# A change to a kernel

A Trainium2 kernel in raw Bass. Each change is traced through the code before it is run; then its result is given, and at the end why.

## The inputs

From the reference program:

~~~python
D_MODEL = 2048
BATCH = 1
SEQ = 512
DEPTH = 1
D_MIX = D_MODEL
NSA_HEADS = 8
NSA_KV_HEADS = 2
NSA_GROUP = NSA_HEADS // NSA_KV_HEADS
NSA_HEAD_DIM = 128
NSA_WIDTH = NSA_HEADS * NSA_HEAD_DIM
NSA_KV_WIDTH = NSA_KV_HEADS * NSA_HEAD_DIM
CMP_BLOCK = 32
CMP_STRIDE = 16
SLC_BLOCK = 64
SLC_TOP_N = 16
WINDOW = 512
SLC_QBLK = 64
WIN_QBLK = 128
RWKV_WIDTH = D_MIX - NSA_WIDTH
RWKV_HEAD_DIM = 64
RWKV_HEADS = RWKV_WIDTH // RWKV_HEAD_DIM
DECAY_LORA = 64
AAA_LORA = 64
SHIFT_COLS = 3 * RWKV_WIDTH + DECAY_LORA + AAA_LORA
NUM_BUCKETS = 32
MAX_DISTANCE = 1024
NORM_EPS = 1e-6
RWKV_GN_EPS = 64e-5
COL_Q = NSA_WIDTH
COL_KV = 6 * NSA_KV_WIDTH
COL_GATE = 3 * NSA_HEADS
COL_ZA = NSA_WIDTH
COL_ZB = RWKV_WIDTH
IN_COLS = COL_Q + COL_KV + COL_GATE + COL_ZA + SHIFT_COLS + COL_ZB
DEPTH_2 = 2
CHUNK = 64
Q_BLOCK = 128
N_MIXERS = 2
EPS = 1e-6
A_HEADS = 16
A_NOPE = 128
A_ROPE = 64
A_QK = A_NOPE + A_ROPE
A_V = 128
A_Q_LORA = 512
A_KV_LORA = 512
A_WIDTH = A_HEADS * A_V
def setup_inputs(seed=0):
    out = dict(first_inputs(seed))
    for name, value in second_inputs(seed + 1).items():
        if name != "x":
            out[name + "_2"] = value
    return out
def setup_inputs(seed=0):
    import zlib
    import numpy as np
    out = dict(_drawn_inputs(seed))
    spreads = {}
    factors = {'cmp_pos_k': 8.0,
     'rwkv_ln_b': 3.672,
     'a_norm_2': 8.0,
     'a_q_norm_2': 8.0,
     'a_kv_norm_2': 8.0,
     'a_q_gain_2': 8.0,
     'a_k_gain_2': 8.0,
     'b_norm_2': 4.89,
     'b_q_gain_2': 8.0,
     'b_k_gain_2': 8.0,
     'b_lambda_q2_2': 36.07,
     'b_lambda_k2_2': 9.693,
     'b_subln_2': 178.058,
     'b_lambda_q1_2': 2.824,
     'b_lambda_k1_2': 5.071}
    for name, (base, spread) in spreads.items():
        noise = np.random.default_rng([zlib.crc32(name.encode()), seed]).standard_normal(out[name].shape)
        drawn = base * np.exp(spread * noise) if base else spread * noise
        out[name] = __import__('jax').numpy.asarray(drawn.astype(out[name].dtype))
    for name, factor in factors.items():
        out[name] = (out[name] * factor).astype(out[name].dtype)
    return out
~~~

## The kernel

This version passes the check below. Parts that the changes do not touch are left out, as marked.

~~~python
from contextlib import ExitStack, contextmanager
import numpy as np
import concourse.bass as bass
from concourse import mybir
F32 = mybir.dt.float32
F32R = mybir.dt.float32r
I32 = mybir.dt.int32
ALU = mybir.AluOpType
ACT = mybir.ActivationFunctionType
AX = mybir.AxisListType.X
P = 128
T = 512
# ... lines 13 to 33 left out
AH, AV = 16, 128
# ... lines 35 to 37 left out
BH = 8
# ... lines 39 to 47 left out
    at, out = 0, {}
# ... lines 49 to 52 left out
def constants():
# ... lines 54 to 57 left out
        at, w = cols[name]
# ... lines 59 to 63 left out
    swap = np.zeros((P, P))
# ... lines 65 to 101 left out
        at = base
# ... lines 103 to 118 left out
def aligned(nc):
    return (nc.sbuf_base + 31) // 32 * 32
class Kernel:
    def __init__(self, nc, ctx, dram):
        self.nc, self.ctx, self.d = nc, ctx, dram
        cc, nconst = const_cols()
        at = [aligned(nc)]
# ... lines 126 to 133 left out
        self.XHT, self.XLT = ([x[:, c, :] for c in range(KT)] for x in (self.XH, self.XL))
        at.append(aligned(nc))
# ... lines 136 to 148 stand in the diff
        self.MIXD = [nc.dram_tensor(f"mixed_scratch_{x}", [KT, P, T], F32).ap() for x in ("hi", "lo")]
# ... lines 150 to 166 left out
    def sb(self, name, shape, dt=F32):
        return self.ctx.enter_context(self.nc.sbuf_tensor(name, shape, dt))
    def sem(self, name):
        if self.scoped is None:
            return self.ctx.enter_context(self.nc.semaphore(name))
        self.scoped.append(self.nc.alloc_semaphore(name=name))
# ... lines 173 to 181 left out
        at, n = self.cc[name]
# ... lines 183 to 186 left out
        at, out = 0, []
# ... lines 188 to 194 left out
def f32(ap):
    return ap.bitcast(F32)
# ... lines 197 to 203 left out
        at = 0
# ... lines 205 to 220 left out
def start(k, st, res_out):
    nc, d, B, C = k.nc, k.d, k.PSB, k.c
    _, xa, tm, dg, ra, cols = k.arena(8 * T, TB * D, 4 * T, TB * P, 2 * P, 16)
    X = xa.rearrange("p (b n) -> p b n", n=D)
    TM = [tm[:, j * T:(j + 1) * T] for j in range(4)]
# ... lines 226 to 250 left out
    with nc.Block() as block:
# ... lines 252 to 292 left out
                nc.tensor.matmul(RSB[:, b * P:(b + 1) * P], C("ones"), DG[:, b, :], start=True, stop=True).then_inc(spread, 1)
# ... lines 294 to 306 left out
        def _(act):
            A = nc.scalar.activation
            def copy(n):
                b, g = by_act[n]
                to, frm = block_of(b, g)
                act.wait_ge(turned, 4 * b + g + 1)
                A(to, frm, ACT.Copy).then_inc(a_copied, 1)
# ... lines 314 to 335 left out
        def _(dve):
# ... lines 337 to 342 left out
            def scale(c):
                if c >= 4:
                    if c % 2:
                        dve.wait_ge(low_v, c // 2 - 1)
                    else:
                        dve.wait_ge(low_p, c // 2 - 1)
                V.scalar_tensor_tensor(out=TM[c % 4], in0=k.RES[:, c, :], scalar=k.prm("pre_g", c), in1=RSB[:, :], op0=ALU.mult, op1=ALU.mult).then_inc(scaled, 1)
# ... lines 350 to 384 left out
    def add(self, w, c0, k0, nk, width=P):
# ... lines 386 to 389 left out
        self.units.append((parts, nk, sum(width for _, width in parts), self.filled[n % 4]))
# ... lines 391 to 397 left out
        _, nk, width, _ = self.units[n]
# ... lines 399 to 404 left out
        at = 0
# ... lines 406 to 408 left out
    def split_high(self, act, n):
        if n >= len(self.units):
            return
        act.wait_ge(self.s_in[n % 4], self.units[n][3])
        if n >= 4:
            self.used(act, n - 4)
        self.nc.scalar.activation(self.shaped(self.high, n), self.shaped(self.raw, n), ACT.Copy).then_inc(self.s_high, 1)
# ... lines 416 to 420 left out
    def matmuls(self, pe, n, bank, xh, xl, k0, start, stop, part=None):
        _, nk, width, _ = self.units[n]
        if part != 1:
            pe.wait_ge(self.s_low, n + 1)
        mm = self.nc.tensor.matmul
# ... lines 426 to 436 left out
        mm = self.nc.tensor.matmul
# ... lines 438 to 451 left out
        mm = self.nc.tensor.matmul
# ... lines 453 to 459 left out
    def tokens(self, pe, n, bank, blocks, xh, xl, k0, start=True, stop=True):
        _, nk, width, _ = self.units[n]
        pe.wait_ge(self.s_low, n + 1)
        mm = self.nc.tensor.matmul
# ... lines 464 to 491 left out
        for _, _, c0 in order[0:2]:
# ... lines 493 to 497 left out
class Room:
    def __init__(self, k, at):
        self.at = [0, 0, at]
        self.flat = [k.STG[:, :, :].rearrange("p a t -> p (a t)"), k.RES[:, :, :].rearrange("p a t -> p (a t)"), k.AR]
        self.size = [2 * T, KT * T, ARENA]
    def take(self, n):
        for j in range(3):
            if self.at[j] + n <= self.size[j]:
                self.at[j] += n
                return self.flat[j][:, self.at[j] - n:self.at[j]]
        assert False, (n, self.at)
    def tiles(self, n, t=T):
        return self.take(n * t).rearrange("p (a t) -> p a t", t=t)
# ... lines 511 to 514 left out
def nsa(k, st, tiles, ntile, res_out):
    nc, d = k.nc, k.d
    B, C = k.PSB, k.c
# ... lines 518 to 522 left out
    VTF = room.take(4 * TB * HD)
    VT = VTF.rearrange("p (r g b d) -> p r g b d", r=2, g=NKV, b=TB)
    FB = VTF[:, 0:T + P]
# ... lines 526 to 528 left out
    Z, EV, S = room.tiles(2), room.tiles(2), room.tiles(3)
    PTC, TM = room.take(T), room.take(T)
# ... lines 531 to 572 left out
    with nc.Block() as block:
# ... lines 574 to 758 left out
        def _(act):
# ... lines 760 to 780 left out
            def copy(n):
                br, tb = br_tb(n)
                act.wait_ge(s_tr, n + 1)
                if n % 4 == 0 and n >= NI:
                    act.wait_ge(s_pv, n // 4 - 2)
                if br == 2:
                    w = wid(n)
                    A(PTC[0:w, tb * P:(tb + 1) * P], B[2 + n % 2][0:w, 0:P], ACT.Copy).then_inc(s_pt, 1)
                else:
                    A(PT[br][:, 0:tb + 1, tb * P:(tb + 1) * P], B[2 + n % 2][:, 0:(tb + 1) * P].rearrange("p (b t) -> p b t", t=P), ACT.Copy).then_inc(s_pt, 1)
# ... lines 791 to 824 left out
        def _(dve):
# ... lines 826 to 910 left out
            def scale(n):
                h, (br, tb), w, j = n // NI, br_tb(n), wid(n), n % 3
                dve.wait_ge(s_exp, n + 1)
                TS(MX[:, 12 + j:13 + j], MX[:, 8 + j:9 + j], 1e-30, None, ALU.max).then_inc(s_sum, 1)
                dve.wait_ge(s_sum, n + 1)
                V.reciprocal(MX[:, 16 + j:17 + j], MX[:, 12 + j:13 + j]).then_inc(s_rec, 1)
                dve.wait_ge(s_rec, n + 1)
                gc = (1, 2, 0)[br] * NH + h
                TTn(MX[:, 20 + j:21 + j], MX[:, 16 + j:17 + j], G[:, tb, gc:gc + 1], ALU.mult).then_inc(s_gate, 1)
                dve.wait_ge(s_gate, n + 1)
                TS(S[:, j, 0:w], S[:, j, 0:w], MX[:, 20 + j:21 + j], None, ALU.mult).then_inc(s_p, 1)
            def output(h):
                dve.wait_ge(s_pv, 3 * h + 3)
                dve.wait_ge(evac_d, where[ZA0 + h] + 1)
                if h:
                    dve.wait_ge(s_xl, h)
                TTn(TM, B[4 + h % 2][:, :], Z[:, h % 2, :], ALU.mult).then_inc(s_out, 1)
# ... lines 928 to 961 left out
class Marks:
    def __init__(self, k, tag, **order):
        self.order = {e: {n: j + 1 for j, n in enumerate(names)} for e, names in order.items()}
        self.sem = {e: k.sem(f"{tag}_{e}") for e in order}
        self.n = {e: len(names) for e, names in order.items()}
        self.next = dict.fromkeys(order, 0)
    def wait(self, eng, i, *steps):
        for s in steps if i >= 0 else ():
            e, name = s.split(".")
            eng.wait_ge(self.sem[e], i * self.n[e] + self.order[e][name])
    def did(self, instruction, e, name):
        assert self.order[e][name] == self.next[e] % self.n[e] + 1, (e, name, self.next[e] % self.n[e])
        self.next[e] += 1
        instruction.then_inc(self.sem[e], 1)
def rwkv(k, st, tiles, first, OU):
    nc, d = k.nc, k.d
    room = Room(k, 8 * T)
    take = room.take
# ... lines 980 to 985 left out
    AR = k.STG
# ... lines 987 to 997 left out
    SQ = take(T)
# ... lines 999 to 1008 left out
    NL = len(LEVELS)
    C, B = k.c, k.PSB
    DECAY = -float(np.exp(-0.5))
    HC = NCH // 2
    heads, halves, levels = range(2), range(2), range(1, NL)
    A_, B_, K_, V_ = 1, 2, 3, 4
    N = Marks(k, "rwkvp",
              pe=["zw", "za", "ss", "rk", "tV", "tB", "tK", "tA", "bs"],
              act=["sgw", "sqk", "sga", "root", "rb", "ew", "ewi", "ewp", "am", "tokV", "tokB", "tokK", "tokA"],
              dve=["z0", "dr", "mr", "dk", "mk", "dv", "mv", "nmax", "nrec", "scan", "lp", "kn", "ba", "bt", "kp", "kt", "at", "rt", "bo", "wc", "bon"])
    G = Marks(k, "rwkvg", pe=["g0", "g1", "g2", "g3", "lm"], dve=["gb0", "gb1", "gb2", "gb3", "t0a", "tt0a", "t0b"])
    S = Marks(k, "rwkvs",
              pool=[f"lot{l}" for l in levels],
              pe=[f"{x}{h}{l}" for l in levels[:-1] for x in "xt" for h in halves] + ["uv"] + [f"{x}{h}{NL - 1}" for x in "xt" for h in halves] + ["pt0", "pt1", "gt0", "h0", "gt1", "h1", "q", "y"] + [f"s{c}" for c in range(1, NCH - 1)] + ["yf"],
              act=[f"xc{h}{l}" for l in levels for h in halves] + ["uvc", "ptc0", "ptc1"],
              dve=[f"ta{h}{l}" for l in levels for h in halves] + ["gti", "hb", "qt"] + [f"su{c}" for c in range(1, NCH - 1)])
# ... lines 1025 to 1049 left out
    def blk(b):
        return slice(b * P, (b + 1) * P)
# ... lines 1052 to 1059 left out
    with nc.Block() as block:
# ... lines 1061 to 1389 left out
        def _(act):
# ... lines 1391 to 1441 left out
            def out_squares(i):
                E.wait(act, i, "pe.cen")
                E.wait(act, i - 1, "pe.vt")
                if 1 <= i <= NPAIR - KEPT:
                    act.wait_ge(o_spill, 32 * i)
                E.did(A(SQ, B[7][:, :], ACT.Square), "act", "sqy")
                E.did(A(Y, B[7][:, :], ACT.Copy), "act", "yc")
# ... lines 1449 to 1780 left out
class Angles:
# ... lines 1782 to 1784 left out
        self.PF, self.CF, self.ANG, self.KF = t[0:4]
# ... lines 1786 to 1789 left out
        self.DM, self.COS, self.SIN = k.angles()
# ... lines 1791 to 1801 left out
        V = self.k.nc.vector
# ... lines 1803 to 1812 left out
    def turns(self, dve, shift):
        V, ANG, KF, KI = self.k.nc.vector, self.ANG, self.KF, self.KI
# ... lines 1815 to 1826 left out
    def wrap(self, dve, out):
        V, ANG, KF = self.k.nc.vector, self.ANG, self.KF
# ... lines 1829 to 1843 left out
def mixed_out(k, st, OU, angles):
    nc = k.nc
    Y = k.AR[:, 8 * T:24 * T].rearrange("p (c t) -> p c t", t=T)
    SQ, ACC = k.STG, k.AR[:, 30 * T:31 * T]
# ... lines 1848 to 1935 left out
def latent_units(st, w, wq, wkv, w_out):
    KU, QRU, QNU, VU, OU, AU = {}, {}, {}, {}, {}, {}
# ... lines 1938 to 1943 left out
    NP = AH // 2
# ... lines 1945 to 1961 left out
        QRU[i] = q_unit(i, AV, 64)
        QNU[i] = q_unit(i, 0, AV)
# ... lines 1964 to 1968 left out
def latent(k, st, units, res_out):
    nc, d = k.nc, k.d
    B, C = k.PSB, k.c
    heads, steps, halves = range(2), range(TB), range(2)
    NP = AH // 2
# ... lines 1974 to 1976 left out
    def take(n, w=0):
        o[w] += n
        assert o[w] <= ends[w], (w, o)
# ... lines 1980 to 1986 stand in the diff
    Z = [XA[:, 4:6, :], XA[:, 6:8, :]]
# ... lines 1988 to 1993 left out
    DM, COS, SIN = k.angles()
# ... lines 1995 to 2001 left out
    SQO, ACC = k.STG, KPR
    NHI = [k.XHT[c] for c in range(8)] + [k.XLT[c] for c in range(8)]
    NLO = [k.ARR[:, c, :] for c in range(KT)]
    SB, TBK, OB, FB, MB = B[0:2], B[2:4], B[4], B[5:7], B[7]
    OBK = (MB, FB[0], FB[1])
    AU, KU, QRU, QNU, VU, OU = units
# ... lines 2008 to 2016 stand in the diff
    for i in range(NP):
        st.by[KU[i]] = lambda eng, i=i: N.wait(eng, i, "pe.k1")
        st.by[QRU[i]] = lambda eng, i=i: N.wait(eng, i, "pe.qr")
        st.by[QNU[i]] = lambda eng, i=i: N.wait(eng, i, "pe.qn1")
        st.by[VU[i]] = lambda eng, i=i: V_.wait(eng, i, "pe.b")
    O = Marks(k, "mlao", pe=["v0", "v1"], dve=["o0", "o1", "lo"], act=["hi"])
    kp_q, kp_s, kp_m, kp_c, gk = (k.sem("kpe_" + x) for x in ("square", "step", "mul", "sums", "gains"))
    a_evac, a_sig, a_sq, a_sum, a_mean, a_root, a_rec, a_norm, a_hi, a_lo = (k.sem("lat_" + x) for x in (
        "evacuated", "sigmoid", "squares", "summed", "mean", "root", "recip", "normed", "hi", "lo"))
    ev_out = [k.sem(f"lat_stored{j}") for j in halves]
# ... lines 2027 to 2037 left out
    def blk(b):
        return slice(b * P, (b + 1) * P)
# ... lines 2040 to 2046 left out
    with nc.Block() as block:
# ... lines 2048 to 2121 left out
        def _(pe):
            mm = nc.tensor.matmul
# ... lines 2124 to 2130 stand in the diff
                N.did(st.features(pe, KU[i], FB[e][:, :], e * P, CH_, CL, 4), "pe", f"k{e}")
            def sums(src, at, n=1):
# ... lines 2133 to 2135 left out
            def key_sums(i, e):
                N.wait(pe, i, f"act.sk{e}")
                if e == 0:
                    N.wait(pe, i - 1, "dve.meanq")
# ... lines 2140 to 2149 left out
            def rotary(i):
                N.wait(pe, i, "dve.kr0")
# ... lines 2152 to 2164 stand in the diff
            def query_sums(i, e):
                N.wait(pe, i, f"act.sq{e}")
                last = sums(SQ[:, e, :], (2 + e) * TB)
                if e:
                    N.did(last, "pe", "qns")
            def value(i, j):
# ... lines 2171 to 2188 stand in the diff
            def turned(i, u):
                for e in heads:
# ... lines 2191 to 2241 left out
            def mean_square(c):
                pe.wait_ge(a_sq, c + 1)
                mm(SB[c // 4][:, :], C("ones"), SQ[:, c % 3, :], start=(c % 4 == 0), stop=(c % 4 == 3)).then_inc(a_sum, 1)
# ... lines 2245 to 2249 left out
            def rotary_key_swap():
                pe.wait_ge(kp_s, 1)
                mm(FB[0][:, :], C("swap"), KPR, start=True, stop=True).then_inc(kp_m, 1)
# ... lines 2253 to 2259 stand in the diff
                tile(t)
                for f in after.get(t, ()):
                    f()
            for i in range(NP):
# ... lines 2264 to 2283 left out
                if more:
                    for e in heads:
                        key_factors(q, e)
                scores(i, 3)
                if more:
                    rotary(q)
                else:
# ... lines 2291 to 2309 stand in the diff
                out_unit(n, 0, 0)
# ... lines 2311 to 2315 left out
            S.wait(pe, NP - 1, "dve.b31")
# ... lines 2317 to 2319 left out
        def _(act):
            A = nc.scalar.activation
# ... lines 2322 to 2335 stand in the diff
                N.did(A(RS[:, at:at + 2 * TB], RM[:, at:at + 2 * TB], ACT.Sqrt), "act", "root" + x)
# ... lines 2337 to 2346 left out
            def copy(i, u):
                if u == 0:
                    O.wait(act, i - 1, "pe.v1")
                if u == 2:
                    O.wait(act, i, "pe.v0")
                for e in heads:
                    R.wait(act, i, f"pe.t{u}{e}")
                    R.did(A(PT[:, e, :, blk(u % 2)], TBK[e][:, :].rearrange("p (b t) -> p b t", t=P), ACT.Copy), "act", f"c{u}{e}")
# ... lines 2355 to 2379 left out
            def split_ahead(x):
                for c in range(4 * x, 4 * x + 4):
                    act.wait_ge(a_norm, c + 1)
                    A(CH_[c], RAW[:, c, :], ACT.Copy).then_inc(a_hi, 1)
            def rotary_key_square():
                act.wait_ge(a_evac, KPE_TILE + 1)
                act.wait_ge(a_sum, 8)
                A(SQ[:, 2, :], KPR, ACT.Square).then_inc(kp_q, 1)
            def square_and_high(n):
                act.wait_ge(h_add, n + 1)
                A(k.XHT[n], k.RES[:, n, :], ACT.Copy, scale=k.prm("a_norm", n)).then_inc(h_hi, 1)
                if n >= 2:
                    act.wait_ge(h_stat, n - 1)
# ... lines 2393 to 2399 stand in the diff
                if n == 13:
                    for h in halves:
# ... lines 2402 to 2418 left out
            for i in range(NP):
# ... lines 2420 to 2436 left out
                copy(i, 1)
                value_copy(i, 1)
# ... lines 2439 to 2451 stand in the diff
                if more:
                    root(q, "q")
            high(NP - 1)
            last = UT + 4 * NP + 3
            for n in range(KT):
# ... lines 2457 to 2462 left out
                A(SQO[:, n % 2, :], RT[n % 6], ACT.Square).then_inc(o_sq, 1)
# ... lines 2464 to 2469 stand in the diff
                    nc.gpsimd.tensor_copy(ACC, SQO[:, 0, :]).then_inc(o_acc, 1)
# ... lines 2471 to 2474 left out
        def _(dve):
            V = nc.vector
            TTn, STT, TS = V.tensor_tensor, V.scalar_tensor_tensor, V.tensor_scalar
            def do(name, ins):
# ... lines 2479 to 2490 stand in the diff
                do("meank", STT(out=RM[:, 0:2 * TB].rearrange("p (e b) -> p e b", e=2), in0=MB[:, 0:2 * TB].rearrange("p (e b) -> p e b", e=2), scalar=1.0 / QK, in1=kpc, op0=ALU.mult, op1=ALU.add))
            def key_diagonals(i):
                N.wait(dve, i, "act.rootk")
                do("reck", V.reciprocal(RS[:, 0:2 * TB], RS[:, 0:2 * TB]))
                N.wait(dve, i, "dve.reck")
                for e in heads:
                    r = RS[:, e * TB:(e + 1) * TB].unsqueeze(2).broadcast_to([P, TB, P])
                    do(f"dg{e}", TTn(SQ[:, e, :].rearrange("p (b t) -> p b t", t=P), C("ident").unsqueeze(1).broadcast_to([P, TB, P]), r, ALU.mult))
# ... lines 2499 to 2505 stand in the diff
                N.wait(dve, i, "pe.qr")
                S.wait(dve, i - 2, "pe.s3")
# ... lines 2508 to 2518 stand in the diff
                N.wait(dve, i, "dve.meanr")
                do("meanq", STT(out=RM[:, 2 * TB:4 * TB].rearrange("p (e b) -> p e b", e=2), in0=MB[:, 2 * TB:4 * TB].rearrange("p (e b) -> p e b", e=2), scalar=1.0 / QK, in1=RM[:, 4 * TB:6 * TB].rearrange("p (b e) -> p e b", e=2), op0=ALU.mult, op1=ALU.add))
                N.wait(dve, i, "act.rootq")
                do("recq", V.reciprocal(RS[:, 2 * TB:4 * TB], RS[:, 2 * TB:4 * TB]))
                N.wait(dve, i, "dve.recq")
                do("rq", TS(RQ[i % 2], RS[:, 2 * TB:4 * TB], QK ** -0.5, None, ALU.mult))
            def bias(i, u):
                S.wait(dve, i, f"pe.s{u}")
                N.wait(dve, i, "dve.rq")
# ... lines 2528 to 2538 left out
            def scale(i, u):
                for e in heads:
                    j = 2 * (u % 2) + e
                    x = S_[:, u % 2, e, :]
                    S.wait(dve, i, f"act.x{u}{e}")
                    R.did(V.reciprocal(MX[:, 8 + j:9 + j], MX[:, 4 + j:5 + j]), "dve", f"r{u}{e}")
                    R.wait(dve, i, f"dve.r{u}{e}")
                    R.did(TS(x, x, MX[:, 8 + j:9 + j], None, ALU.mult), "dve", f"p{u}{e}")
            def output(i, j):
                O.wait(dve, i, f"pe.v{j}")
                if j == 0:
                    dve.wait_ge(z_in[i % 2], 16 * (i // 2) + 16)
                z = Z[i % 2][:, :, half(j)]
                O.did(TTn(z, OB[:, :].rearrange("p (e q) -> p e q", e=2), z, ALU.mult), "dve", f"o{j}")
# ... lines 2553 to 2653 left out
            for i in range(NP):
# ... lines 2655 to 2678 left out
                if not more:
                    low(i - 1)
                bias(i, 3)
                if more:
# ... lines 2683 to 2692 stand in the diff
            output(NP - 1, 1)
            low(NP - 1)
            last = UT + 4 * NP + 3
            for n in range(KT):
# ... lines 2697 to 2719 left out
def layer3(k, st, units, carry):
    nc, d = k.nc, k.d
    B, C = k.PSB, k.c
    HALF = range(2)
    NS = 2 * TB
    XH, XL, ACC = carry
# ... lines 2726 to 2731 left out
    def take(n, w=0):
        o[w] += n
        assert o[w] <= ends[w], (w, o)
        return flat[w][:, o[w] - n:o[w]]
    def tiles(n, w=0):
        return take(n * T, w).rearrange("p (a t) -> p a t", t=T)
    QF, KF = tiles(2, 3), tiles(2, 3)
    QNH, QNL, KNH, KNL = ([k.RESR[:, 4 + 2 * n + c, :] for c in HALF] for n in range(4))
    OUTS = tiles(8, 3)
    S_ = take(4 * T, 3).rearrange("p (j c t) -> p j c t", c=2, t=T)
    TM = k.EXT[:, 0:2, :]
    DM, PT = tiles(TB), tiles(TB)
# ... lines 2744 to 2746 left out
        return x.rearrange("p (b n) -> p b n", b=2)
# ... lines 2748 to 2753 stand in the diff
    PQF, CQF = take(TB, 2), take(TB, 2)
# ... lines 2755 to 2758 left out
    PF, CF, ANG = PT[:, 2, :], PT[:, 3, :], TM[:, 0, :]
# ... lines 2760 to 2762 left out
    FB, SB, TBK, OB, MB = B[0:2], B[2:4], B[4], B[5:7], B[7]
# ... lines 2764 to 2768 left out
    p_scores, p_turned, p_values, p_osq, p_qsum, p_ksum, p_rk, p_v, p_lam, p_ot = (s("d_pe_" + x) for x in (
        "scores", "turned", "values", "out_sums", "q_sums", "k_sums", "key_factors", "v_tokens", "lambda", "out_turned"))
    v_bias, v_max, v_nmax, v_rec, v_pa, v_prob, v_evac, v_rqr, v_rqx, v_dg, v_key, v_osr, v_o, v_oz, v_lo, v_lam, v_gate, v_rs = (s("d_dve_" + x) for x in (
        "biased", "max", "scaled_max", "recips", "first", "probs", "evacuated", "q_recip", "q_factor", "diag", "keys", "out_recip", "out", "out_gated", "out_low", "lambda", "gated", "norm"))
    a_kroot, a_exp, a_pt, a_sq, a_root, a_rs, a_sig, a_os, a_oroot, a_hi, a_lam, a_oc = (s("d_act_" + x) for x in (
        "key_roots", "exps", "pt", "squares", "roots", "norm", "sigmoid", "out_squares", "out_root", "out_high", "lambda", "out_copied"))
# ... lines 2775 to 2780 stand in the diff
    def blk(b):
        return slice(b * P, (b + 1) * P)
# ... lines 2783 to 2795 left out
    with nc.Block() as block:
# ... lines 2797 to 2840 left out
        def _(pe):
# ... lines 2842 to 2865 left out
            def values(b, halves=HALF):
# ... lines 2867 to 2870 left out
                else:
                    pe.wait_ge(v_bias, NS * BH)
# ... lines 2873 to 2880 left out
            def out_sums(b):
                if b + 1 < BH:
                    pe.wait_ge(a_root, b + 2)
# ... lines 2884 to 2891 stand in the diff
                    last = mm(MB[:, :], C("ones"), TM[:, j, :], start=(j == 0), stop=(j == 1))
                last.then_inc(p_osq, 1)
            def sums(p, n, x0, done):
                pe.wait_ge(a_sq, 4 * p + 2 * n + 2)
# ... lines 2896 to 2899 left out
                for c in HALF:
                    for b in range(TB):
                        at = n * NS + c * TB + b
                        last = mm(MB[:, at:at + 1], SQ[:, c, blk(b)], C("ones", 0, 1), start=True, stop=True)
                last.then_inc(done, 1)
# ... lines 2905 to 2913 stand in the diff
                        pe.wait_ge(v_evac, evacs(p, 2 + c))
                    last = st.tokens(pe, U0 + 16 * p + 8 + u, FB[c], (2 * c, 2 * c + 1), XH, XL, 4 * u, u == 0, u == 3)
# ... lines 2916 to 2919 left out
            def row_norm():
                mm(OB[0][:, :], C("ones"), ACC, start=True, stop=True).then_inc(p_rs, 1)
# ... lines 2922 to 3012 left out
                    out_turned(n - 1)
# ... lines 3014 to 3022 stand in the diff
            def exps(a, u):
                g = nth(a, u)
                for c in HALF:
# ... lines 3026 to 3028 left out
                    Ac(x, x, ACT.Exp, scale=slope(a), bias=MX[:, 6 + j:7 + j], accum_out=MX[:, 12 + j:13 + j]).then_inc(a_exp, 1)
            def copy(a, u):
                act.wait_ge(p_turned, nth(a, u) + 1)
                if u == 0 and a:
                    act.wait_ge(p_values, 2 * a)
                if a == 0 and u == 0:
                    act.wait_ge(pos_s, NPOS)
                Ac(PTH[:, :, blk(u)], TBK[:, :].rearrange("p (b t) -> p b t", t=P), ACT.Copy).then_inc(a_pt, 1)
            def square(p, i):
# ... lines 3038 to 3041 left out
                        act.wait_ge(v_key, 2 * (p - 1) + c + 1)
# ... lines 3043 to 3048 stand in the diff
                for c in HALF:
                    act.wait_ge(v_evac, evacs(p, c))
                    Ac(QNH[c], QF[:, c, :], ACT.Copy).then_inc(a_qhi, 1)
            def key_high(p):
                if p:
                    act.wait_ge(p_scores, NS * p)
                for c in HALF:
                    act.wait_ge(v_key, 2 * p + c + 1)
                    Ac(KNH[c], KF[:, c, :], ACT.Copy).then_inc(a_khi, 1)
            def root(p):
# ... lines 3059 to 3061 left out
                Ac(RQM[:, 0:NS], MB[:, 0:NS], ACT.Sqrt, scale=1.0 / HD, bias=LM[:, 6:7]).then_inc(a_root, 1)
# ... lines 3063 to 3070 left out
            def out_squares(b, halves=HALF):
                for j in halves:
                    act.wait_ge(p_values, 2 * b + j + 1)
                    if b:
                        act.wait_ge(v_lo, 2 * b)
                    Ac(TM[:, j, :], ob(b)[j][:, :], ACT.Square).then_inc(a_os, 1)
# ... lines 3077 to 3098 left out
            for p in range(BH):
# ... lines 3100 to 3127 left out
                st.split_high(act, m + 8)
                if a >= 0:
# ... lines 3130 to 3135 stand in the diff
                    high(b)
                if a >= 0:
# ... lines 3138 to 3184 left out
        def _(dve):
# ... lines 3186 to 3197 left out
            def distances():
                npos = [0]
                def do(ins):
                    npos[0] += 1
                    ins.then_inc(pos_s, 1)
                    dve.wait_ge(pos_s, npos[0])
# ... lines 3204 to 3303 left out
            def output(b):
                dve.wait_ge(a_oroot, b + 1)
                V.reciprocal(RS, RS).then_inc(v_osr, 1)
                dve.wait_ge(v_osr, b + 1)
                dve.wait_ge(v_gate, 2 * b + 2)
                for j in HALF:
                    STT(out=TM[:, j, :], in0=ob(b)[j][:, :], scalar=k.prm("subln", j), in1=RS, op0=ALU.mult, op1=ALU.mult).then_inc(v_o, 1)
                for j in HALF:
                    dve.wait_ge(v_o, 2 * b + j + 1)
                    STT(out=TM[:, j, :], in0=TM[:, j, :], scalar=1.0 - LAM_INIT, in1=Z[b % 2][:, j, :], op0=ALU.mult, op1=ALU.mult).then_inc(v_oz, 1)
            def low(b):
                for j in HALF:
                    dve.wait_ge(a_hi, 2 * b + j + 1)
                    if b >= BH - 2:
                        TTn(XL[2 * b + j], TM[:, j, :], f32(XH[2 * b + j]), ALU.subtract).then_inc(v_lo, 1)
                    else:
                        TTn(r32(HL[:, 2 + j, :]), TM[:, j, :], HL[:, j, :], ALU.subtract).then_inc(v_lo, 1)
            def out_evac(n):
                st.used(dve, OU[n, 1])
                dve.wait_ge(rt_in[n % 4], 16 * (n // 4) + 16)
                if n >= 2:
# ... lines 3325 to 3330 stand in the diff
                if p:
# ... lines 3332 to 3430 left out
def layers(k, dram, stop):
    st = Stream(k, "w")
    tiles, first = layer1_tiles(st, dram["w_in"][0, :, :])
# ... lines 3434 to 3456 left out
def kernel(**inputs):
# ... lines 3458 to 3463 left out
    dram = {n: nc.dram_tensor(n, a.shape, mybir.dt.from_np(a.dtype), kind="ExternalInput").ap() for n, a in arrays.items()}
    dram["out"] = nc.dram_tensor("out", (1, T, D), F32, kind="ExternalOutput").ap()
# ... lines 3466 to 3468 left out
~~~

## The check

Each version is built for the chip and then run in the instruction-level simulator with its race detector on. The run must end, and the outputs must be finite and agree with the reference within bounds. A version can fail by a data race, a semaphore race, a deadlock, NaN or inf, wrong values, a read of memory that it has not written, or a refusal by the build. The simulator fills memory that was never written with NaN and refuses most reads of bytes that still belong to an earlier tile. The race detector takes semaphore waits and drains, with what follows from them, as order. Queue order serves between TensorE's matmuls and transposes, except in the row-tile case below; on another engine it does not order a compute instruction's write after an earlier compute instruction's read, whatever the distance. It also counts as data races, when nothing orders them, two engines on one PSUM bank and 32-partition quadrant, reads included; two matmuls from different row tiles of one tiling mode into one bank and quadrant; and two Pool instructions in which different Q7 cores both read or both write the same 16 partitions, the cores being counted from each operand's start partition. A wait on an engine's compute instruction covers its earlier compute instructions. Most reads of SBUF or PSUM bytes last written under another tensor's name are refused, padding included.

## Change 1, to the kernel above

~~~diff
--- before.py
+++ after.py
@@ -136,13 +136,17 @@
         self.C = self.sb("C", [P, nconst])
         self.CR = nc.alloc_sbuf_tensor_at("CR", [P, 3, T], F32R, offset=at[3] + 4 * cc["bones"][0])
         self.PRM = self.sb("PRM", [P, 2 * P])
+        at.append(aligned(nc))
         self.STG = self.sb("STG", [P, 2, T])
+        self.STGR = nc.alloc_sbuf_tensor_at("STGR", [P, 2, T], F32R, offset=at[4])
         at = aligned(nc)
         self.AR = self.sb("AR", [P, ARENA])
         self.ARR = nc.alloc_sbuf_tensor_at("ARR", [P, KT, T], F32R, offset=at + 4 * 8 * T)
+        self.SQR = nc.alloc_sbuf_tensor_at("SQR", [P, 2, T], F32R, offset=at + 4 * 24 * T)
         at = aligned(nc)
         self.EXT = self.sb("EXT", [P, EXTRA, T])
         self.EXTR = nc.alloc_sbuf_tensor_at("EXTR", [P, EXTRA, T], F32R, offset=at)
+        self.ONESR = self.sb("ONESR", [P, P], F32R)
         self.PSB = [ctx.enter_context(nc.psum_tensor(f"PS{i}", [P, T], F32)) for i in range(8)]
         self.PROJ = nc.dram_tensor("proj_scratch", [NPROJ, P, T], F32).ap()
         self.RESD = nc.dram_tensor("residual_scratch", [KT, P, T], F32).ap()
@@ -1980,7 +1984,11 @@
         return k.AR[:, o[w] - n:o[w]]
     def tiles(n, w=0):
         return take(n * T, w).rearrange("p (a t) -> p a t", t=T)
-    KN, QN = ([tiles(2) for _ in halves] for _ in range(2))
+    KNH, KNL, QNH = ([k.EXTR[:, 2 * n + j, :] for j in halves] for n in range(3))
+    QNL = [k.ARR[:, j, :] for j in halves]
+    take(2 * T)
+    KF = tiles(2)
+    take(4 * T)
     QRG, KR, SQ, SWS = tiles(2), tiles(2), tiles(3), take(T)
     XA, XB = (x[:, 0:8, :] for x in (k.XHF, k.XLF))
     S_ = XA[:, 0:4, :].rearrange("p (j e) t -> p j e t", j=2)
@@ -2008,9 +2016,11 @@
     AT = 25
     UT = KU[1]
     N = Marks(k, "mlap",
-              pe=["k0", "k1", "kn", "rk0", "rk1", "qr", "qn0", "sw", "qn1", "qrs", "qns"],
-              act=["sk0", "sk1", "rootk", "sqr", "sq0", "sq1", "rootq"],
-              dve=["ck0", "ck1", "meank", "reck", "dg0", "dg1", "kg0", "kr0", "kg1", "kr1", "qg", "cq0", "sws", "qc", "qa", "cq1", "meanr", "meanq", "recq", "rq"])
+              pe=["k0", "k1", "kn", "rk0", "rk1", "qr", "qn0", "qrs", "qn1", "qns"],
+              act=["sk0", "sk1", "rootk", "kh0", "kh1", "sqr", "sq0", "sq1", "rootq"],
+              pool=["kl0", "kl1"],
+              dve=["ck0", "ck1", "meank", "reck", "dg0", "dg1", "kg0", "kr0", "kg1", "kr1", "qg", "cqh0", "cq0", "cqh1", "cq1", "meanr", "meanq", "recq", "rq"])
+    W = Marks(k, "mlar", pe=["sw"], dve=["sws", "qc", "qa"])
     V_ = Marks(k, "mlav", pe=["a", "b"], act=["a", "b"])
     S = Marks(k, "mlas", pe=[f"s{u}" for u in steps], dve=[f"{x}{u}{e}" for u in steps for e in heads for x in "bm"], act=[f"x{u}{e}" for u in steps for e in heads])
     R = Marks(k, "mlat", dve=[f"{x}{u}{e}" for u in steps for e in heads for x in "rp"], pe=[f"t{u}{e}" for u in steps for e in heads], act=[f"c{u}{e}" for u in steps for e in heads])
@@ -2124,7 +2134,10 @@
             ident = C("ident")
             def key(i, e):
                 if i:
-                    N.wait(pe, i - 1, ("dve.sws", "dve.cq1")[e])
+                    if e:
+                        N.wait(pe, i - 1, "dve.cq1", "act.sq1")
+                    else:
+                        W.wait(pe, i - 1, "dve.sws")
                 else:
                     pe.wait_ge(kp_s, 4)
                     pe.wait_ge(a_lo, 8)
@@ -2152,13 +2165,13 @@
                 N.did(st.features(pe, QRU[i], FB[0][:, :], 0, CH_, CL, 0), "pe", "qr")
             def query(i, e):
                 if e:
-                    N.wait(pe, i, "dve.cq0")
+                    N.wait(pe, i, "dve.cq0", "act.sq0")
                 else:
                     N.wait(pe, i, "dve.kr1")
                 N.did(st.features(pe, QNU[i], FB[1][:, :], e * P, CH_, CL, 0), "pe", f"qn{e}")
             def swap(i):
                 N.wait(pe, i, "dve.qg", "act.sqr")
-                N.did(mm(FB[0][:, :], C("swap"), QRG[:, i % 2, :], start=True, stop=True), "pe", "sw")
+                W.did(mm(FB[0][:, :], C("swap"), QRG[:, i % 2, :], start=True, stop=True), "pe", "sw")
             def rotary_sums(i):
                 N.wait(pe, i, "act.sqr")
                 N.did(sums(SQ[:, 2, :], 4 * TB, 2), "pe", "qrs")
@@ -2171,18 +2184,24 @@
                 if i + 1 < NP:
                     N.wait(pe, i + 1, f"dve.ck{j}")
                 else:
-                    N.wait(pe, i, ("dve.sws", "dve.cq1")[j])
+                    if j:
+                        N.wait(pe, i, "dve.cq1", "act.sq1")
+                    else:
+                        W.wait(pe, i, "dve.sws")
                 V_.did(st.tokens(pe, VU[i], FB[j], (2 * j, 2 * j + 1), CH_, CL, 4), "pe", "ab"[j])
             def scores(i, u):
                 if u == 0:
                     if i == 0:
                         pe.wait_ge(a_mean, 2)
-                    N.wait(pe, i, "dve.cq1", "dve.qa", "dve.kr1")
+                    N.wait(pe, i, "dve.cq1", "pool.kl1")
+                    W.wait(pe, i, "dve.qa")
                     S.wait(pe, i - 1, "dve.b31")
                 else:
                     S.wait(pe, i, f"dve.b{u - 1}1")
                 for e in heads:
-                    mm(SB[e][:, :], QN[i % 2][:, e, blk(u)], KN[i % 2][:, e, :], start=True, stop=False)
+                    mm(SB[e][:, :], QNH[e][:, blk(u)], KNH[e], start=True, stop=False)
+                    mm(SB[e][:, :], QNH[e][:, blk(u)], KNL[e], start=False, stop=False)
+                    mm(SB[e][:, :], QNL[e][:, blk(u)], KNH[e], start=False, stop=False)
                 for e in heads:
                     last = mm(SB[e][:, :], QRG[rows(e), i % 2, blk(u)], KR[rows(e), i % 2, :], start=False, stop=True)
                 S.did(last, "pe", f"s{u}")
@@ -2253,7 +2272,7 @@
             after = {t: [lambda t=t: mean_square(t - 2)] for t in range(2, 10)}
             after.update({10: [rotary_key], 11: [rotary_key_swap], 13: [lambda: key(0, 0), lambda: key(0, 1)], 14: [lambda: key_sums(0, 0), lambda: key_sums(0, 1)],
                           15: [lambda: key_factors(0, 0), lambda: key_factors(0, 1), lambda: rotary(0), lambda: query(0, 0)],
-                          16: [lambda: swap(0), lambda: query(0, 1), lambda: rotary_sums(0)], 17: [lambda: query_sums(0, 0), lambda: query_sums(0, 1)],
+                          16: [lambda: swap(0), lambda: rotary_sums(0), lambda: query(0, 1)], 17: [lambda: query_sums(0, 0), lambda: query_sums(0, 1)],
                           AT - 1: [lambda: scores(0, 0)]})
             first_tiles()
             for t in range(2, AT):
@@ -2291,19 +2310,19 @@
                     out_unit(1, 1)
                 values(i, 0)
                 if more:
+                    swap(q)
                     query(q, 0)
                 turned(i, 2)
                 if more:
-                    swap(q)
+                    rotary_sums(q)
                     query(q, 1)
-                    rotary_sums(q)
                 else:
                     out_unit(2, 1)
                 turned(i, 3)
                 if more:
                     query_sums(q, 0)
+                    query_sums(q, 1)
                     scores(q, 0)
-                    query_sums(q, 1)
             out_unit(0, 0, 0)
             values(NP - 1, 1)
             for n in (1, 2):
@@ -2322,14 +2341,18 @@
             def key_square(i, e):
                 N.wait(act, i, f"dve.ck{e}")
                 N.wait(act, i - 1, "pe.qns")
-                N.did(A(SQ[:, e, :], KN[i % 2][:, e, :], ACT.Square), "act", f"sk{e}")
+                N.did(A(SQ[:, e, :], KF[:, e, :], ACT.Square), "act", f"sk{e}")
             def rotary_square(i):
                 N.wait(act, i, "dve.qg")
                 N.wait(act, i - 1, "pe.qrs")
                 N.did(A(SQ[:, 2, :], FB[0][:, :], ACT.Square), "act", "sqr")
             def query_square(i, e):
-                N.wait(act, i, f"dve.cq{e}", f"pe.rk{e}")
-                N.did(A(SQ[:, e, :], QN[i % 2][:, e, :], ACT.Square), "act", f"sq{e}")
+                N.wait(act, i, f"pe.qn{e}", f"pe.rk{e}")
+                N.did(A(SQ[:, e, :], FB[1][:, :], ACT.Square), "act", f"sq{e}")
+            def key_high(i, e):
+                N.wait(act, i, f"dve.kg{e}")
+                S.wait(act, i - 1, "pe.s3")
+                N.did(A(KNH[e], KF[:, e, :], ACT.Copy), "act", f"kh{e}")
             def root(i, x):
                 at = 0 if x == "k" else 2 * TB
                 N.wait(act, i, "dve.mean" + x)
@@ -2393,7 +2416,7 @@
                 A(GT[:, n % 2, :], k.RES[:, n, :], ACT.Square).then_inc(h_sq, 1)
             after = {6: [lambda: mean_root(0)], 7: [lambda: split_ahead(0)], 10: [rotary_key_square, lambda: mean_root(1)], 11: [lambda: split_ahead(1)],
                      13: [lambda: key_square(0, 0), lambda: key_square(0, 1), lambda: st.split_high(act, KU[0] + 3)], 14: [lambda: root(0, "k")],
-                     15: [lambda: st.split_high(act, QRU[0] + 3), lambda: rotary_square(0), lambda: query_square(0, 0), lambda: st.split_high(act, QNU[0] + 3)],
+                     15: [lambda: st.split_high(act, QRU[0] + 3), lambda: key_high(0, 0), lambda: key_high(0, 1), lambda: rotary_square(0), lambda: query_square(0, 0), lambda: st.split_high(act, QNU[0] + 3)],
                      16: [lambda: query_square(0, 1)], 17: [lambda: root(0, "q")]}
             for n in range(KT):
                 square_and_high(n)
@@ -2439,13 +2462,15 @@
                 st.split_high(act, UT + 4 * i + 5)
                 if not more:
                     high(i - 1)
+                if more:
+                    key_high(q, 0)
+                    key_high(q, 1)
+                    rotary_square(q)
                 exps(i, 3)
-                if more:
-                    rotary_square(q)
+                st.split_high(act, UT + 4 * i + 6)
+                if more:
+                    query_square(q, 0)
                 copy(i, 2)
-                if more:
-                    query_square(q, 0)
-                st.split_high(act, UT + 4 * i + 6)
                 if more:
                     query_square(q, 1)
                 copy(i, 3)
@@ -2464,6 +2489,12 @@
                 A(NHI[n], RT[n % 6], ACT.Copy, scale=k.prm("b_norm", n)).then_inc(o_hi, 1)
         @block.gpsimd
         def _(pool):
+            Pt = nc.gpsimd.tensor_tensor
+            for i in range(NP):
+                for e in heads:
+                    N.wait(pool, i, f"act.kh{e}")
+                    S.wait(pool, i - 1, "pe.s3")
+                    N.did(Pt(KNL[e], KF[:, e, :], f32(KNH[e]), ALU.subtract), "pool", f"kl{e}")
             for n in range(KT):
                 pool.wait_ge(o_sq, n + 1)
                 if n == 0:
@@ -2479,12 +2510,14 @@
                 N.did(ins, "dve", name)
             def key_copy(i, e):
                 N.wait(dve, i, f"pe.k{e}")
-                S.wait(dve, i - 2, "pe.s3")
-                do(f"ck{e}", V.tensor_copy(KN[i % 2][:, e, :], FB[e][:, :]))
+                N.wait(dve, i - 1, f"pool.kl{e}")
+                do(f"ck{e}", V.tensor_copy(KF[:, e, :], FB[e][:, :]))
             def query_copy(i, e):
                 N.wait(dve, i, f"pe.qn{e}")
-                S.wait(dve, i - 2, "pe.s3")
-                do(f"cq{e}", V.tensor_copy(QN[i % 2][:, e, :], FB[1][:, :]))
+                S.wait(dve, i - 1, "pe.s3")
+                do(f"cqh{e}", V.tensor_copy(QNH[e], FB[1][:, :]))
+                N.wait(dve, i, f"dve.cqh{e}")
+                do(f"cq{e}", TTn(QNL[e], FB[1][:, :], f32(QNH[e]), ALU.subtract))
             def key_means(i):
                 N.wait(dve, i, "pe.kn")
                 kpc = KPC.unsqueeze(1).broadcast_to([P, 2, TB])
@@ -2499,7 +2532,7 @@
             def keys(i):
                 for e in heads:
                     N.wait(dve, i, f"pe.rk{e}")
-                    x = KN[i % 2][:, e, :]
+                    x = KF[:, e, :]
                     do(f"kg{e}", STT(out=x, in0=x, scalar=GK, in1=FB[e][:, :], op0=ALU.mult, op1=ALU.mult))
                     do(f"kr{e}", TTn(KR[rows(e), i % 2, :], KPR[rows(e), :], FB[e][rows(e), :], ALU.mult))
             def rotary_gain(i):
@@ -2508,11 +2541,11 @@
                 do("qg", TS(QRG[:, i % 2, :], FB[0][:, :], k.prm("q_gain", 1), None, ALU.mult))
             def rotary_turn(i):
                 x = QRG[:, i % 2, :]
-                N.wait(dve, i, "pe.sw")
-                do("sws", TTn(SWS, FB[0][:, :], SIN, ALU.mult))
-                do("qc", TTn(x, x, COS, ALU.mult))
-                N.wait(dve, i, "dve.qc")
-                do("qa", TTn(x, x, SWS, ALU.add))
+                W.wait(dve, i, "pe.sw")
+                W.did(TTn(SWS, FB[0][:, :], SIN, ALU.mult), "dve", "sws")
+                W.did(TTn(x, x, COS, ALU.mult), "dve", "qc")
+                W.wait(dve, i, "dve.qc")
+                W.did(TTn(x, x, SWS, ALU.add), "dve", "qa")
             def query_factors(i):
                 N.wait(dve, i, "pe.qns")
                 do("meanr", TS(RM[:, 4 * TB:6 * TB], MB[:, 4 * TB:6 * TB], 1.0 / QK, EPS, ALU.mult, ALU.add))
@@ -2683,10 +2716,10 @@
                     rotary_gain(q)
                 output(i, 0)
                 if more:
+                    rotary_turn(q)
                     query_copy(q, 0)
-                    rotary_turn(q)
+                scale(i, 3)
                 st.split_low(dve, UT + 4 * i + 6)
-                scale(i, 3)
                 if more:
                     query_copy(q, 1)
                     query_factors(q)
@@ -2748,6 +2781,7 @@
     VTH = [[values_of(k.XL[:, 12 + 2 * j + c, :]) for c in HALF] for j in HALF]
     VTL = [[values_of(x) for x in pair] for pair in ((k.CR[:, 0, :], k.CR[:, 1, :]), (k.CR[:, 2, :], k.EXTR[:, 6, :]))]
     SQ, HL = tiles(2, 2), tiles(4, 2)
+    SQH, SQL, TMH, TML = k.STGR, k.SQR, k.EXTR[:, 1, :], k.EXTR[:, 0, :]
     RB, RS = ACC, k.AR[:, 31 * T:32 * T]
     o[2], ends[2] = 32 * T, ARENA
     RQM, RQ, MX, LM = take(16, 2), [take(8, 2), take(8, 2)], take(36, 2), take(8, 2)
@@ -2775,6 +2809,8 @@
     o_spill, x_back, rt_in = s("d_out_spilled"), [s(f"d_x_back{j}") for j in range(3)], [s(f"d_res_in{j}") for j in range(4)]
     o_done = [s(f"d_out_stored{j}") for j in HALF]
     p_rs, g_os = s("d_pe_norm"), s("d_pool_out_squares")
+    v_ones = s("d_dve_ones")
+    a_sqhi, g_sqlo, g_ohi, g_olo = s("d_act_squares_high"), s("d_pool_squares_low"), s("d_pool_out_squares_high"), s("d_pool_out_squares_low")
     a_qhi, a_khi, v_qlo, v_klo, v_ptl, v_vhi = (s("d_" + x) for x in ("q_high", "k_high", "q_low", "k_low", "probs_low", "values_high"))
     for p in range(BH):
         st.by[U0 + 16 * p + 11] = lambda eng, p=p: eng.wait_ge(p_v, 2 * p + 2)
@@ -2884,8 +2920,9 @@
                 else:
                     pe.wait_ge(a_oroot, b)
                 if b < BH - 2:
-                    pe.wait_ge(g_os, b + 1)
-                    mm(MB[:, :], C("ones"), TM[:, 0, :], start=True, stop=True).then_inc(p_osq, 1)
+                    pe.wait_ge(g_olo, b + 1)
+                    mm(MB[:, :], k.ONESR[:, :], TMH, start=True, stop=False)
+                    mm(MB[:, :], k.ONESR[:, :], TML, start=False, stop=True).then_inc(p_osq, 1)
                     return
                 pe.wait_ge(a_os, 2 * b + 2)
                 for j in HALF:
@@ -2905,9 +2942,12 @@
             def key_factors(p):
                 if p >= 2:
                     pe.wait_ge(v_o, 2 * (p - 1))
+                if p == 0:
+                    pe.wait_ge(v_ones, 1)
                 for c in HALF:
-                    pe.wait_ge(a_sq, 4 * p + 2 + c + 1)
-                    mm(OB[c][:, :], C("ones"), SQ[:, c, :], start=True, stop=True).then_inc(p_rk, 1)
+                    pe.wait_ge(g_sqlo, 2 * p + c + 1)
+                    mm(OB[c][:, :], k.ONESR[:, :], SQH[:, c, :], start=True, stop=False)
+                    mm(OB[c][:, :], k.ONESR[:, :], SQL[:, c, :], start=False, stop=True).then_inc(p_rk, 1)
             def value_unit(p, u):
                 for c in HALF:
                     if u == 0:
@@ -3014,9 +3054,20 @@
             out_turned(KT - 1)
         @block.gpsimd
         def _(pool):
-            for b in range(BH - 2):
+            Pt = nc.gpsimd.tensor_tensor
+            def out_squares(b):
                 pool.wait_ge(a_os, 2 * b + 2)
-                nc.gpsimd.tensor_tensor(TM[:, 0, :], TM[:, 0, :], TM[:, 1, :], ALU.add).then_inc(g_os, 1)
+                Pt(TM[:, 0, :], TM[:, 0, :], TM[:, 1, :], ALU.add).then_inc(g_os, 1)
+                pool.wait_ge(g_os, b + 1)
+                nc.gpsimd.tensor_copy(TMH, TM[:, 0, :]).then_inc(g_ohi, 1)
+                pool.wait_ge(g_ohi, b + 1)
+                Pt(TML, TM[:, 0, :], f32(TMH), ALU.subtract).then_inc(g_olo, 1)
+            for p in range(BH):
+                if p >= 2:
+                    out_squares(p - 2)
+                for c in HALF:
+                    pool.wait_ge(a_sqhi, 2 * p + c + 1)
+                    Pt(SQL[:, c, :], SQ[:, c, :], f32(SQH[:, c, :]), ALU.subtract).then_inc(g_sqlo, 1)
         @block.scalar
         def _(act):
             Ac = nc.scalar.activation
@@ -3043,6 +3094,11 @@
                 else:
                     act.wait_ge(p_qsum, p + 1)
                 Ac(SQ[:, c, :], (QF, KF)[i // 2][:, c, :], ACT.Square).then_inc(a_sq, 1)
+            def square_high(p, c):
+                act.wait_ge(a_sq, 4 * p + 2 + c + 1)
+                if p:
+                    act.wait_ge(v_gate, 2 * p)
+                Ac(SQH[:, c, :], SQ[:, c, :], ACT.Copy).then_inc(a_sqhi, 1)
             def query_high(p):
                 if p:
                     act.wait_ge(p_scores, NS * p)
@@ -3130,6 +3186,8 @@
                     exps(a, 2)
                 for i in (2, 3):
                     square(p, i)
+                for c in HALF:
+                    square_high(p, c)
                 st.split_high(act, m + 9)
                 st.split_high(act, m + 10)
                 if b >= 0:
@@ -3325,6 +3383,7 @@
                     dve.wait_ge(p_ot, n - 1)
                 TTn(OT[n % 2], OUB[n % NFIRST][:, :], RT[n % 4], ALU.add).then_inc(v_evac, 1)
             row_norm()
+            V.tensor_copy(k.ONESR[:, :], C("ones")).then_inc(v_ones, 1)
             for p in range(BH):
                 a, b, m = p - 1, p - 2, U0 + 16 * p + 3
                 st.split_low(dve, m)
~~~

### Trace

1. Hunks in order.
 - Kernel: adds views STGR (over STG) and SQR (AR at 24T), and a tensor ONESR.
 - latent buffers: KN/QN become KNH, KNL, QNH in EXTR 0 to 5, QNL in ARR 0 and 1, and KF in AR.
 - Marks: N gains kh, pool.kl and cqh; sw, sws, qc and qa move to W.
 - PE: key, query and value waits, and swap's mark; scores becomes three float32r products plus the rotary one; rotary_sums, swap and query_sums are reordered.
 - ACT: key_square reads KF, query_square reads FB[1], key_high is new; loop order changes.
 - Pool: a loop writing KNL. DVE: query_copy writes QNH and QNL; rotary_turn and split_low move.
 - layer3: SQH, SQL, TMH, TML, new semaphores, split sums of squares in MB and OB.

2. Marks order. `did` asserts the listed order per engine.
 - PE startup: query(0,0) gives qn0 at t=15; at t=16 come swap (on W), rotary_sums qrs, then qn1; qns follows at 17. The list reads `"qn0", "qrs", "qn1", "qns"`.
 - A middle trip issues swap(q), query(q,0), rotary_sums(q), query(q,1), then both query_sums, the same order.
 - ACT issues rootk, kh0, kh1, sqr, sq0, sq1, rootq, matching its list.
 - DVE issues qg, then cqh0, cq0, cqh1, cq1. W takes sws, qc, qa separately, so moving them does not break N's count.

3. Key path. DVE writes KF at ck, then kg in place. ACT waits `dve.kg{e}` and scores s3 of i-1, then writes KNH. Pool waits `act.kh{e}` and writes KNL. PE at u=0 waits `pool.kl1`, which covers kl0 and, through Pool's waits, kh1. The next key_copy waits `pool.kl{e}` of i-1. KNH is read through f32 of the EXTR view that wrote it, so the name agrees. Pool touches only SBUF, all from partition 0. This path is ordered; any other users of EXT in latent would stand in omitted lines.

4. Could the new PE waits on ACT close a cycle? query(q,1) waits `act.sq0`. ACT reaches sq0 after key_high, rotary_square, exps(i,3) and split_high(UT+4i+6). key_high needs kg1 and s3(i); rotary_square needs qg, which needs qr, issued after scores(i,3). exps(i,3) needs bias(i,3), which DVE issues before rotary_gain. The split waits for the use of unit UT+4i+2. If that were QNU[q], its release `pe.qn1` would wait on the later sq0 and the queues would stop. value(i,j) waits `dve.ck{j}` of i+1, so VU[i] is consumed after KU[i+1]; with UT=KU[1] that suggests UT+4i+1 is VU[i] and UT+4i+2 is QRU[q], released by qr. The placement of split UT+4i+5 after value_copy(i,1) fits. latent_units is partly omitted, so the cycle is unlikely, though not excluded by a printed line.

5. Query path. PE writes FB[1] at qn0. DVE follows: `N.wait(dve, i, f"pe.qn{e}")`, `S.wait(dve, i - 1, "pe.s3")`, then `V.tensor_copy(QNH[e], FB[1][:, :])` and the subtraction that reads FB[1] again. ACT follows with `N.wait(act, i, f"pe.qn{e}", f"pe.rk{e}")` and `ACT.Square` on FB[1]. Are these two engines ordered on that bank?
 The removed text waited on `dve.cq{e}` and read QN in SBUF. The new wait names only PE steps.
 First trip, i=0, e=0: S.wait with i-1 = -1 emits nothing, so DVE needs qn0 of trip 0. ACT needs qn0 and rk0 of trip 0, and rk0 was already issued at t=15 before query(0,0). Both are released by the same matmul.

6. Indirect order is sought both ways.
 - DVE before ACT: query_square(0,0) follows rotary_square(0), which waits `dve.qg`. qg precedes cqh0 on DVE, so it says nothing of cqh0 or cq0.
 - ACT before DVE: query_copy(0,0) waits no ACT step. A preceding rotary_turn waits W's sw, which waits `act.sqr`; sqr precedes sq0, so it does not cover sq0.
 - The join comes later: query(0,1) waits both `dve.cq0` and `act.sq0`. That protects the next write into FB[1] but orders neither reader against the other.

7. Middle trip, q=i+1. DVE: rotary_turn(q), query_copy(q,0), scale(i,3). ACT: exps(i,3), split, query_square(q,0), copy(i,2). exps(i,3) depends on bias(i,3), earlier than cqh0 on DVE. So sq0(q) is unordered with cqh0(q) and cq0(q). For e=1, ACT's copy(i,2) waits a PE transpose of step 2, whose probabilities precede query_copy(q,1); again no order. The last pair, i=7, has the same pattern.

8. Both accesses cover all 128 partitions of one bank, hence every quadrant. The Trainium skill's PSUM page states that a ScalarE read and a VectorE read on one bank and quadrant at once is a collision, and the check counts reads. The suspicion at FB[1] stands, on every trip. By contrast rotary_square reads FB[0] only after `dve.qg`, and sws reaches it after swap, so that bank is ordered.

9. layer3, briefly. TML overlays TM[:,0] and TMH overlays TM[:,1]. Pool adds, waits g_os, copies to TMH, waits g_ohi, then subtracts in place; each read uses the name that last wrote the bytes, and PE waits g_olo. key_factors waits g_sqlo, and ONESR is covered by `v_ones`. The wait `v_gate` 2p before SQH rests partly on omitted gate lines. None of this runs before latent.

10. Forecast: the unordered ACT and DVE reads of FB[1] come first, already in pair 0 of latent and on every schedule, since no wait links them. The possible cycle of step 4 is weaker. The race detector should report a PSUM bank conflict.

Verdict before the run: it fails with a data race (chance of passing: 4 in 100).

### Result

The version failed with a data race.

~~~text
PsumBankConflict: PSUM bank conflict (core 0): Activation READ(PS6) and the earlier DVE READ(PS6) both use PSUM bank 6, partitions 0-31, and nothing orders them: the earlier instruction is DVE instruction #1601 and engine Activation is only synchronized with DVE instructions through #1600.
Prior Instruction I-21857 : DVE TensorCopy wait:S[mlap_pe]>=7 out=[dt.float32r@EXTR_56_set+2048:[[3584, 128], [1, 512]]] in=[dt.float32@PS6_set:[[512, 128], [1, 512]]]  update:S[mlap_dve]++1
Current Instruction I-20646 : ACT Activation wait:S[mlap_pe]>=4 out=[dt.float32@AR_set+10240:[[17064, 128], [1, 512]]] in=[dt.float32@PS6_set:[[512, 128], [1, 512]], 0, 1, 0] func=ActivationFunctionType.Square  update:S[mlap_act]++1
~~~

## Trying a fix

Step 5 found this: PS6 is FB[1], the earlier read is query_copy's tensor_copy (#1601, `mlap_pe` 7), and the later one is query_square's Square. ACT is synchronized only through #1600. A repair must order Square against both DVE reads; here it can wait on `dve.cq{e}`, behind both.

~~~diff
--- before.py
+++ after.py
@@ -2348,5 +2348,5 @@
                 N.did(A(SQ[:, 2, :], FB[0][:, :], ACT.Square), "act", "sqr")
             def query_square(i, e):
-                N.wait(act, i, f"pe.qn{e}", f"pe.rk{e}")
+                N.wait(act, i, f"dve.cq{e}", f"pe.rk{e}")
                 N.did(A(SQ[:, e, :], FB[1][:, :], ACT.Square), "act", f"sq{e}")
             def key_high(i, e):
~~~

`cq{e}` follows the second DVE read of FB[1] and, through `cqh{e}`, the PE write, so every trip is ordered. The next PE write still waits on `act.sq{e}`. The printed path to `cq0` needs only `sqr` and earlier copies, not `copy(i, 2)`; `cq1` needs `sq0` and `exps(i, 3)`, both earlier on ACT. A cycle looks unlikely. The remaining risk is a later fault hidden in the new layer3 paths or omitted buffer users. Chance of passing: 77 in 100.

The patched version passed the check.

The run confirms that the patched wait removes the conflict and that no deadlock or second fault follows in the simulator; the patched version was not run on a chip. It cures the fault and keeps the direct PSUM read, giving up the overlap of the Square with the DVE reads. The forecast's "needs only `sqr` and earlier copies" is false: `kr1`, which `query(q, 0)` awaits, also needs `rootk`, another earlier ACT step.

## Why change 1 failed

The rule is the check's: two engines on one PSUM bank and quadrant, reads included, must be ordered. A common matmul before both readers does not order them against each other. Before the change ACT squared `QN` in SBUF after `dve.cq{e}`, so DVE alone read `FB[1]` there.

A chip would be harmed if the reads overlap: the Trainium skill's PSUM page has a ScalarE read with a VectorE read raising `PSUM_COLLISION`, with wrong data read.

The trace in hindsight. The trace's forecast was right. Step 5 decided it, by finding both `FB[1]` readers released by `qn0`; step 8 supplied the bank rule. Step 6's "A preceding rotary_turn waits W's sw" is likely false for pair 0: its start-up DVE lines are left out, and ACT is synchronized through #1600, directly before the copy, while `swap(0)` follows `query(0, 0)` on PE. The conclusion stands without it. Step 4's possible cycle rested on omitted unit order. The patched version keeps those unit waits and ran to its end, so that cycle did not occur. The same run passed through the layer3 paths of step 9, gate lines included.

To carry over. When a change makes a second engine read a PSUM bank directly instead of an SBUF copy, check that waits, direct or through other engines, order it against every access that another engine makes to that bank and quadrant, and not only after the matmul that wrote it.
